# A change to a kernel

A Trainium2 kernel in Tile. Each change is traced through the code before it is run; then its result is given, and at the end why.

## The inputs

From the reference program:

~~~python
D_MODEL = 2048
BATCH = 1
SEQ = 256
DEPTH = 1
MIX_WIDTH = D_MODEL
POOL_WIDTH = MIX_WIDTH // 2
POOL_WINDOWS = (2, 4, 8, 16)
POOL_GROUP = POOL_WIDTH // len(POOL_WINDOWS)
ATTN_WIDTH = MIX_WIDTH - POOL_WIDTH
HEAD_DIM = 128
N_HEADS = ATTN_WIDTH // HEAD_DIM
DILATED_PATTERNS = ((128, 1), (512, 4), (2048, 16))
MAX_WINDOW = max(w for w, _ in DILATED_PATTERNS)
Q_BLOCK = 128
IN_WIDTH = POOL_WIDTH + 3 * ATTN_WIDTH
D_FF = 4 * D_MODEL
NORM_EPS = 1e-6
N_BRANCH = 4
BRANCH_WIDTH = 512
EPS = 1e-6
N_MOD = 6
DA_HEADS = 4
DA_QK_DIM = 64
DA_V_DIM = 128
N_BUCKETS = 32
MAX_DISTANCE = 128
ML_HEADS = 4
ML_DIM = 128
ML_CONV = 4
GLA_HEADS = 4
GLA_DK = 64
GLA_DV = 128
GLA_RANK = 16
GLA_TAU = 16.0
CHUNK = 64
S5_CH = 16
S5_GROUPS = BRANCH_WIDTH // S5_CH
S5_STATE = 64
FFN_HIDDEN = -(-(8 * D_MODEL) // (3 * 256)) * 256
DA_QK_W = DA_HEADS * 2 * DA_QK_DIM
DA_V_W = DA_HEADS * DA_V_DIM
ML_W = ML_HEADS * ML_DIM
GLA_K_W = GLA_HEADS * GLA_DK
GLA_V_W = GLA_HEADS * GLA_DV
def setup_inputs(seed=0):
    out = dict(first_inputs(seed))
    for name, value in second_inputs(seed + 1).items():
        if name != "x":
            out[name + "_2"] = value
    return out
def setup_inputs(seed=0):
    import zlib
    import numpy as np
    out = dict(_drawn_inputs(seed))
    spreads = {}
    factors = {'ada_b_2': 3.315,
     'norm_g_2': 7.569,
     'gla_ba_2': 6.012,
     's5_a_re_2': 64.0,
     's5_a_im_2': 64.0,
     's5_log_dt_2': 64.0,
     's5_b_re_2': 64.0,
     's5_b_im_2': 64.0,
     's5_c_re_2': 64.0,
     's5_c_im_2': 64.0,
     's5_glu_b_2': 64.0,
     'b_gate_2': 36.443,
     'rel_bias_2': 7.784}
    for name, (base, spread) in spreads.items():
        noise = np.random.default_rng([zlib.crc32(name.encode()), seed]).standard_normal(out[name].shape)
        drawn = base * np.exp(spread * noise) if base else spread * noise
        out[name] = __import__('jax').numpy.asarray(drawn.astype(out[name].dtype))
    for name, factor in factors.items():
        out[name] = (out[name] * factor).astype(out[name].dtype)
    return out
~~~

## The kernel

This version passes the check below. Parts that the changes do not touch are left out, as marked.

~~~python
import math
from collections import deque
import numpy as np
import concourse.bass as bass
import concourse.tile as tile
from concourse import mybir
F32 = mybir.dt.float32
F32R = mybir.dt.float32r
U8 = mybir.dt.uint8
AF = mybir.ActivationFunctionType
ALU = mybir.AluOpType
AX = mybir.AxisListType
PSUM = bass.MemoryType.PSUM
# ... lines 14 to 19 stand in the diff
IN_ORDER = (("h", 0), ("u", 6), ("u", 7), ("h", 1), ("h", 2), ("u", 4), ("u", 5), ("h", 3), ("h", 4),
            ("u", 2), ("u", 3), ("h", 5), ("h", 6), ("h", 7), ("u", 0), ("u", 1))
BB = 16
LIMIT = 4.5
BIG = 1.0e30
MAGIC = 12582912.0
_COLS = {}
_n = 0
for _name, _w in (
    ("g_mix", 16), ("pool_scale", 8), ("pool_g", 8), ("attn_g", 8), ("g_mlp", 16), ("g_fin", 16),
# ... lines 30 to 41 left out
def build(tc, I, out, dbg=None, stop=None):
    nc = tc.nc
    V, S, G, E = nc.vector, nc.scalar, nc.gpsimd, nc.tensor
    dbg = dbg or {}
    queued = {"V": 0.0, "A": 0.0}
# ... lines 47 to 51 left out
    def note(e, o, ns):
        queued[e] += (70 if e == "V" else 190) * 1e-3 + free_size(o) * ns * 1e-3
    def act(o, i, f=AF.Identity, scale=1.0, bias=0.0, accum=None):
        if f == AF.Identity and isinstance(bias, float) and bias == 0.0 and isinstance(scale, float):
            f = AF.Copy
        kw = {} if accum is None else {"accum_out": accum}
        S.activation(out=o, in_=i, func=f, scale=scale, bias=bias, **kw)
        note("A", o, 0.833)
    def stt(o, a, s, b, op0, op1, accum=None, eng=None):
        kw = {} if accum is None else {"accum_out": accum}
        (eng or V).scalar_tensor_tensor(out=o, in0=a, scalar=s, in1=b, op0=op0, op1=op1, **kw)
        if eng is None:
            note("V", o, 1.04)
    def tt(o, a, b, op, eng=None):
        (eng or V).tensor_tensor(out=o, in0=a, in1=b, op=op)
        if eng is None:
            note("V", o, 1.04)
    def ts(o, a, s1, op0, s2=None, op1=None, eng=None):
        if op1 is None:
            (eng or V).tensor_scalar(out=o, in0=a, scalar1=s1, scalar2=None, op0=op0)
        else:
            (eng or V).tensor_scalar(out=o, in0=a, scalar1=s1, scalar2=s2, op0=op0, op1=op1)
        if eng is None:
            note("V", o, 0.52)
    MUL, ADD, SUB, MAX, MIN = ALU.mult, ALU.add, ALU.subtract, ALU.max, ALU.min
# ... lines 77 to 79 left out
    base = tc.alloc_tile_pool(name="base", bufs=1, side="left")
    wraw = tc.alloc_tile_pool(name="wraw", bufs=RB, side="left")
    whl = tc.alloc_tile_pool(name="whl", bufs=HB, side="left")
    apool = tc.alloc_tile_pool(name="apool", bufs=16, side="left")
    psum = tc.alloc_tile_pool(name="psum", bufs=1, space=PSUM)
    rstack = []
    def rpool(name, bufs=1):
        p = tc.alloc_tile_pool(name=name, bufs=bufs, side="right", reuse_waits="tile")
        rstack.append(p)
        return p
# ... lines 90 to 93 left out
    def pmm():
        return psum.tile([P, 512], F32, tag="mm", name="mm", bufs=4)
    def psd():
        return psum.tile([P, 512], F32, tag="sd", name="sd", bufs=3)
    def psy():
        return psum.tile([P, 512], F32, tag="sy", name="sy", bufs=1)
    cols = base.tile([P, NCOL], F32, tag="cols", name="cols")
    kc = base.tile([P, NKC], F32, tag="kc", name="kc")
    ones = base.tile([P, 1], F32, tag="ones", name="ones")
    mod = base.tile([P, 96], F32, tag="mod", name="mod")
# ... lines 104 to 108 left out
    def col(name, k=0, n=1):
        c = _COLS[name] + k
        return cols[:, c:c + n]
    def small(tag, w, bufs=2):
        return base.tile([P, w], F32, tag=tag, name=tag, bufs=bufs)
    def sq_tile():
        return base.tile([P, T], F32, tag="sqt", name="sqt", bufs=3)
    def tmp_tile():
        return base.tile([P, T], F32, tag="tmpt", name="tmpt", bufs=3)
    def row_tile(tag):
        return base.tile([P, T], F32, tag=tag, name=tag, bufs=1)
    def atile():
        return apool.tile([P, 512], F32R, tag="A", name="A")
    def split_hi(dst, src, g=None):
        act(dst[:, 0:T], src, scale=1.0 if g is None else g)
    def split_lo(dst, src, g=None):
# ... lines 125 to 128 left out
    def split(dst, src, g=None):
        split_hi(dst, src, g)
        split_lo(dst, src, g)
    class Ssq:
        def __init__(self, tag):
            self.acc = row_tile(tag)
            self.first = True
        def square(self, src, scale=1.0):
            if self.first:
                self.first = False
                act(self.acc, src, AF.Square, scale=scale)
                return lambda: None
            q = sq_tile()
            act(q, src, AF.Square, scale=scale)
            return lambda: tt(self.acc, self.acc, q, ADD)
        def add(self, src, scale=1.0):
            self.square(src, scale)()
    def token_sums(acc, name):
        ps = psd()
        for h in range(2):
            E.matmul(ps[:, h:h + 1], acc[:, h * 128:(h + 1) * 128], ones[:, 0:1], start=True, stop=True)
        return ps
    def rstd(ps, n, w=2, eps=1e-6, tag="rstd"):
        c = small(tag, w)
        ts(c, ps[:, 0:w], 1.0 / n, MUL, eps, ADD)
        act(c, c, AF.Sqrt)
        V.reciprocal(out=c, in_=c)
        return c
    def preload(f):
        act(small("pre", 1), ones, f)
    def bcast(c, dst=None):
        ps = psd()
        for h in range(2):
            E.matmul(ps[:, h * 128:(h + 1) * 128], c[:, h:h + 1].to_broadcast([P, P]), ident, start=True, stop=True)
        if dst is None:
            return ps[:, 0:T]
        act(dst, ps[:, 0:T])
    class Unit:
        def __init__(self, w, nb, mm, fin=None, start=None):
            self.w, self.nb, self.mm, self.fin, self.start = w, nb, mm, fin, start
            self.hi = self.lo = None
            self.urgent = False
    groups = []
    seq = []
    def group(units, phases=None, before=None):
        groups.append((units, phases or [list(range(units[0].nb))], before))
    state = {"dma": 0, "hi": 0, "lo": 0, "done": 0}
    raws = {}
    def issue_dma():
        while state["dma"] < len(seq) and state["dma"] < state["lo"] + RB:
            u = seq[state["dma"]]
            r = wraw.tile([P, 2048], F32, tag="raw", name="raw")
# ... lines 181 to 183 left out
    def pump_hi(most=99):
        while most and state["hi"] < state["dma"] and state["hi"] < state["done"] + HB:
# ... lines 186 to 188 left out
            u.hi = whl.tile([P, 2048], F32R, tag="hi", name="hi")
            act(u.hi[:, 0:w], raws[state["hi"]][:, 0:w])
            state["hi"] += 1
    def pump_lo():
        while state["lo"] < state["hi"]:
# ... lines 194 to 196 left out
            tt(u.lo[:, 0:w], raws.pop(state["lo"])[:, 0:w], u.hi[:, 0:w].bitcast(F32), SUB)
# ... lines 198 to 201 left out
    done = set()
    laters = []
    nexts = []
    def spawn(gen, prio=5):
        clock[1] += 1
        tasks.append([prio, clock[1], gen, 0])
        tasks.sort(key=lambda t: t[:2])
    def slot(force=False):
        clock[0] += 1
        for t in list(tasks):
            if t[3] > clock[0]:
                continue
            if not force and (queued["V"] > LIMIT or queued["A"] > LIMIT):
                break
            try:
                t[3] = clock[0] + (next(t[2]) or 1)
            except StopIteration:
                tasks.remove(t)
    def until(name):
        while name not in done:
            slot(True)
    def drain():
        while tasks:
            slot(True)
    def settle():
        while laters:
            laters.pop(0)()
    def follow():
        now = list(nexts)
        nexts.clear()
        for f in now:
            f()
    def pe_time(us):
        for e in queued:
            queued[e] = max(0.0, queued[e] - us)
    lstack = []
    def run_group(g):
        units, phases, before = g
        if before:
            before()
        for pi, ks in enumerate(phases):
            last = pi == len(phases) - 1
            for u in units:
                if pi == 0 and u.start:
                    u.start(u)
                u.mm(u, ks)
                pe_time(5.25 * len(ks) / 16)
                if last:
                    state["done"] += 1
                    if not u.urgent:
                        pump_hi()
                    follow()
                    if u.fin:
                        u.fin(u)
                    if u.urgent:
                        settle()
                        pump_hi()
                    pump_lo()
# ... lines 260 to 271 stand in the diff
            u.count = 0
        def mm(u, ks):
            for j in ks:
                mm3(u.ps[:, 0:T], u, j, xs[j], u.count == 0, u.count == nb - 1)
                u.count += 1
# ... lines 277 to 282 stand in the diff
            if u.q == 0:
                shared["ps"] = [pmm(), pmm()]
        def mm(u, ks):
            for kk in range(4):
                j = u.q * 4 + kk
                wh = u.hi[:, kk * 512:(kk + 1) * 512]
                wl = u.lo[:, kk * 512:(kk + 1) * 512]
                for t in range(2):
                    xh = xs[j][:, t * 128:(t + 1) * 128]
                    xl = xs[j][:, T + t * 128:T + (t + 1) * 128]
                    ps = shared["ps"][t]
                    E.matmul(ps, xh, wh, start=(j == 0), stop=False)
                    E.matmul(ps, xh, wl, start=False, stop=False)
                    E.matmul(ps, xl, wh, start=False, stop=(j == 15))
        us = []
        for q in range(4):
            u = Unit(ws[q], 16, mm, (lambda u: fin(shared["ps"])) if q == 3 else None, start)
            u.q = q
            us.append(u)
        return us
    wm = I["wm"]
    wi = [0]
    def nextw():
        wi[0] += 1
        return wm[wi[0] - 1]
    env = {}
    X1 = [None] * 16
    XO = [None] * 16
    XM = [None] * 16
    def v_fin(g):
        def fin(pss):
            until("stats")
            for t in range(2):
                act(env["v1"][:, t, g * 512:(g + 1) * 512], pss[t], scale=env["r1c"][:, t:t + 1])
        return fin
    for g in range(2):
        for u in swapped([nextw() for _ in range(4)], X1, v_fin(g)):
            group([u])
    def u_fin(m):
        def fin(ps):
            if m % 2 == 0:
                env["u"] = env["mwork"].tile([P, 2, T], F32, tag="u", name="u", bufs=2)
            tt(env["u"][:, m % 2, :], ps, env["r1b"], MUL)
            if m % 2 == 1:
                spawn(pool_mix(m // 2, env["u"]), 4)
        return fin
    def pool_mix(g, u):
# ... lines 330 to 335 left out
        while step < w:
# ... lines 337 to 346 left out
        ps = psd()
# ... lines 348 to 368 left out
        def fin(ps):
            until("r1b")
            env["q"] = env["awork"].tile([P, T], F32, tag="q", name="q", bufs=2)
            stt(env["q"], ps, 128.0 ** -0.5, env["r1b"], MUL, MUL)
        return fin
    def k_fin(h):
        def fin(ps):
            k = env["awork"].tile([P, T], F32, tag="k", name="k", bufs=2)
            tt(k, ps, env["r1b"], MUL)
            spawn(dil_head(h, env["q"], k), 3)
# ... lines 379 to 381 left out
        ps = psd()
# ... lines 383 to 397 left out
        V.reciprocal(out=dn, in_=dn)
# ... lines 399 to 430 left out
    def wo_unit(m):
        def start(u):
            ps = pmm()
            ps2 = psy() if m == 0 else pmm() if m == 1 else ps
            u.ps = [ps[:, 0:T], ps2[:, T:2 * T]]
            u.n = [0, 0]
        def mm(u, ks):
            for j in ks:
                until(f"pool{j // 2}" if j < 8 else f"head{j - 8}")
                i = j // 8
                mm3(u.ps[i], u, j, XO[j], u.n[i] == 0, u.n[i] == 7)
                u.n[i] += 1
# ... lines 443 to 461 left out
        u.urgent = m >= 14
# ... lines 463 to 468 left out
    us = [wo_unit(m) for m in range(16)]
# ... lines 470 to 472 left out
    FF = [None] * 16
    def up_fin(c, j):
        def fin(ps):
            until("mlp_r")
            z = tmp_tile()
            tt(z, ps, env["r1b"], MUL)
            stt(z, z, 0.0, z, MAX, MUL)
            FF[j] = env["bp"].tile([P, 512], F32R, tag="B", name="B", bufs=BB)
            split_hi(FF[j], z)
            laters.append(lambda: split_lo(FF[j], z))
        return fin
    def down_fin(c, m):
        def fin(ps):
            x = env["x"][:, m, :]
            tt(x, x, ps, ADD)
            if c == 3:
                laters.append(env["ssq_f"].square(x))
                laters.append(env["ssq_g"].square(x, col("g_fin", m)))
        return fin
    LATE = [list(range(14)), [14, 15]]
    for c in range(4):
        us = [dense(nextw(), XM, up_fin(c, j), urgent=j >= 14) for j in range(16)]
        if c == 0:
            group(us[0:2], LATE)
            us = us[2:]
        for u in us:
            group([u])
        us = [dense(nextw(), FF, down_fin(c, m), urgent=c == 3 and m == 15) for m in range(16)]
        group(us[0:2], LATE)
        for u in us[2:]:
            group([u])
    n_block1 = len(groups)
    H = [None] * 16
# ... lines 506 to 508 left out
    def copy_fin(key, tag, scale=1.0, after=None):
        def fin(ps):
            proj[key] = pj(tag)
            act(proj[key], ps, scale=scale)
            if after:
                after()
        return fin
    def silu2_fin(key, tag):
        def fin(ps):
            t = tmp_tile()
            act(t, ps, AF.Tanh, scale=0.5)
            proj[key] = pj(tag)
            stt(proj[key], t, 1.0, ps, ADD, MUL)
        return fin
    def tanh_fin(key, tag, after=None):
        def fin(ps):
            proj[key] = pj(tag)
            act(proj[key], ps, AF.Tanh, scale=0.5)
            if after:
                after()
        return fin
    def conv_fin(key, tag, tile_i, s):
        def fin(ps):
            y = tmp_tile()
            act(y, ps, scale=col("conv", 24 + tile_i))
            proj[key] = pj(tag)
            def taps():
                for j in (2, 1, 0):
                    d = 3 - j
                    stt(y[:, d:T], ps[:, 0:T - d], col("conv", j * 8 + tile_i), y[:, d:T], MUL, ADD)
                nexts.append(silu)
            def silu():
                t = tmp_tile()
                act(t, y, AF.Tanh, scale=0.5)
                ts(y, y, 0.5 * s, MUL)
                stt(proj[key], t, 1.0, y, ADD, MUL)
            laters.append(taps)
        return fin
    def vtok_fin(key, tag, ext=0):
        def fin(pss):
            w = 128 + ext
            v = env["pj"].tile([P, 2, 4, w], F32, tag=tag, name=tag, bufs=1)
            for t in range(2):
                act(v[:, t, :, 0:128], pss[t].rearrange("p (h d) -> p h d", d=128))
            if ext:
                V.memset(v[:, :, :, 128:w], 1.0)
# ... lines 555 to 575 stand in the diff
        group([dense(nextw(), H, silu2_fin(("gr", j), f"pc{4 + j}"))], None, start_d if j == 0 else None)
    for j in range(4):
        group([dense(nextw(), H, conv_fin(("mq", j), f"pb{j}", j, 1.0))])
    for j in range(4):
        group([dense(nextw(), H, conv_fin(("mk", j), f"pb{4 + j}", 4 + j, 128.0 ** -0.5))])
    for u in swapped([nextw() for _ in range(4)], H, vtok_fin("mv", "pvb", 2)):
        group([u])
    for j in range(4):
        group([dense(nextw(), H, tanh_fin(("mo", j), f"pb{8 + j}"))])
    def start_b():
        done.add("b_in")
    def before_a():
        until("c_out")
    for j in range(4):
        group([dense(nextw(), H, copy_fin(("dq", j), f"pc{j}", 0.125))], None, before_a if j == 0 else None)
    for j in range(4):
        group([dense(nextw(), H, copy_fin(("dk", j), f"pc{4 + j}"))], None, start_b if j == 0 else None)
    for u in swapped([nextw() for _ in range(4)], H, vtok_fin("dv", "pv")):
        group([u])
    def start_a():
        done.add("a_in")
    def chain(*fs):
        for f in fs:
            yield from f()
    outs = {}
    ready = {}
    class Work:
        def __init__(self, name):
            self.pool = rpool(name)
        def __call__(self, tag, shape, bufs=1, dt=F32):
            return self.pool.tile(shape, dt, tag=tag, name=tag, bufs=bufs)
        def end(self):
            rfree(self.pool)
    def otile():
        return env["op"].tile([P, 2048], F32R, tag="O", name="O", bufs=1)
    def logsig(x, e):
        act(e, x, AF.Abs)
        act(e, e, AF.Exp, scale=-1.0)
        act(e, e, AF.Ln, bias=1.0)
        stt(x, x, 0.0, e, MIN, SUB)
    def head_scale(ss, gain):
        ts(ss, ss, 1.0 / 128.0, MUL, 1e-6, ADD)
        yield
        act(ss, ss, AF.Sqrt)
        V.reciprocal(out=ss, in_=ss)
        ts(ss, ss, gain, MUL)
    def back(key):
        y, mulkey = ready[key]
        o4 = otile()
# ... lines 625 to 646 left out
    def gla():
# ... lines 648 to 657 left out
        ps = psd()
# ... lines 659 to 664 left out
        ks = [wk("gk", [P, 2, T], 2) for _ in range(2)]
        for i in range(2):
            for m in range(2):
                G.tensor_copy(out=qs[i][:, m], in_=proj[("gq", m)])
                G.tensor_copy(out=ks[i][:, m], in_=proj[("gk", m)])
# ... lines 670 to 760 left out
    def mlstm():
# ... lines 762 to 764 left out
        sm = proj["sm"]
# ... lines 766 to 777 left out
        act(rh, rh, AF.Exp, scale=-1.0)
        yield 2
        ps = psd()
# ... lines 781 to 829 left out
    def diffattn():
# ... lines 831 to 865 left out
        def head(h, bias):
# ... lines 867 to 869 left out
            for m in range(2):
                o = 64 * m
                ps = psd()
# ... lines 873 to 875 left out
                mx = small("mx", 2, 4)
                V.tensor_tensor_reduce(s[:, 0:128], ps[:, 0:128], bias[:, 0:128], 1.0, -3.0e38, ADD, MAX, mx[:, 0:1])
                V.tensor_tensor_reduce(s[:, 128:384], ps[:, 128:384], bias[:, 128:384], 1.0, -3.0e38, ADD, MAX, mx[:, 1:2])
                note("V", s, 1.6)
                ts(mx, mx, -1.0, MUL)
# ... lines 881 to 887 left out
            V.reciprocal(out=dn, in_=dn)
            ts(dn[:, 2:4], dn[:, 2:4], nl, MUL)
            for c0, c1, t in ((0, 128, 0), (128, 384, 1)):
                ts(pr[1][:, c0:c1], pr[1][:, c0:c1], dn[:, 2 + t:3 + t], MUL)
                stt(pr[0][:, c0:c1], pr[0][:, c0:c1], dn[:, t:t + 1], pr[1][:, c0:c1], MUL, ADD)
            yield 2
            pt = psd()
# ... lines 895 to 899 left out
            op = psd()
# ... lines 901 to 903 left out
            for t in range(2):
                sq = sq_tile()
                act(sq[:, 0:128], op[:, t * 128:(t + 1) * 128], AF.Square, accum=ss[:, t * 4 + h:t * 4 + h + 1])
            act(dv[:, :, h, :], op[:, 0:T].rearrange("p (t d) -> p t d", d=128))
            done.add(f"da{h}")
        for h in range(4):
            if h >= 2:
                while f"da{h - 2}" not in done:
                    yield
            bias = nxt
            spawn(head(h, bias), 5)
# ... lines 915 to 918 left out
        while not all(f"da{h}" in done for h in range(4)):
            yield
        yield from head_scale(ss, 0.8)
        dd = dv.rearrange("p t h d -> p (t h) d")
        tt(dd, dd, ss.unsqueeze(2).to_broadcast([P, 8, 128]), MUL)
        wk.end()
# ... lines 925 to 930 stand in the diff
        act(w["dt"], ldt, AF.Exp)
        tt(w["t1"], w["dt"], are, MUL)
        act(w["mag"], w["t1"], AF.Exp)
        tt(w["th"], w["dt"], aim, MUL)
        ts(w["k"], w["th"], 1.0 / (2 * math.pi), MUL, MAGIC, ADD)
        ts(w["k"], w["k"], -MAGIC, ADD)
# ... lines 937 to 939 left out
        for c in (c1, c2, c3):
            stt(w["th"], w["k"], -c, w["th"], MUL, ADD)
        ts(w["th"], w["th"], 3.1415925, MIN, -3.1415925, MAX)
        ts(w["rho"], w["th"], 1.0 / (2 * math.pi), MUL)
        ts(w["rhi"], w["rho"], MAGIC / 4096.0, ADD)
        ts(w["rhi"], w["rhi"], -MAGIC / 4096.0, ADD)
        for i, c in enumerate((c1, c2, c3)):
            stt(w["t1"], w["rhi"], -c, w["th"] if i == 0 else w["t1"], MUL, ADD)
        ts(w["rlo"], w["t1"], 1.0 / (2 * math.pi), MUL)
        yield
        act(w["t1"], w["th"], AF.Sin)
        act(w["t2"], w["th"], AF.Sin, scale=0.5)
        tt(w["abi"], w["t1"], w["mag"], MUL)
        tt(w["t2"], w["t2"], w["t2"], MUL)
        ts(w["t2"], w["t2"], -2.0, MUL, 1.0, ADD)
        tt(w["abr"], w["t2"], w["mag"], MUL)
        ts(w["abr"], w["abr"], -1.0, ADD)
# ... lines 957 to 959 left out
        V.reciprocal(out=w["rd"], in_=w["t1"])
# ... lines 961 to 966 left out
        tt(w["t1"], w["t1"], w["t2"], SUB)
# ... lines 968 to 970 left out
        for i in range(2):
            G.memset(bbd[i], 0.0)
        z2 = []
        def table(s):
            f = wk("s_f", [P, T])
            kk = wk("s_k", [P, T])
            act(kk, iota, scale=w["rho"][:, s:s + 1], bias=MAGIC)
            yield
            tab = tabs[s] = wk("s_tab", [P, 2, T], 2)
            ts(kk, kk, -MAGIC, ADD)
            stt(f, iota, w["rhi"][:, s:s + 1], kk, MUL, SUB)
            stt(f, iota, w["rlo"][:, s:s + 1], f, MUL, ADD)
            ts(f, f, 0.5, MIN, -0.5, MAX)
# ... lines 984 to 991 left out
        for ut in range(4):
            us = slice(4 * ut, 4 * ut + 4)
# ... lines 994 to 1018 left out
            for r in range(4):
# ... lines 1020 to 1036 left out
                for i in range(2):
                    V.tensor_tensor_scan(t1[:, i], mg, t3[:, i], 0.0, MUL, ADD)
                    note("V", t1[:, i], 2.1)
# ... lines 1040 to 1044 left out
                tt(t1[:, 0], t2[:, 0], t2[:, 1], SUB)
# ... lines 1046 to 1053 left out
            stt(y, u, col("s5_d", ut), yp[:, 0:T], MUL, ADD)
            yield
            g = wk("s_k", [P, T])
            act(g, y, AF.Square)
            ts(g, g, 0.044715, MUL, 1.0, ADD)
            tt(g, g, y, MUL)
            yield
            act(g, g, AF.Tanh, scale=math.sqrt(2.0 / math.pi))
            stt(u, g, 1.0, y, ADD, MUL)
# ... lines 1063 to 1065 left out
        ts(hb, col("glu_b", 0, 4), 0.5, MUL)
        gates = []
        for m in range(4):
# ... lines 1069 to 1071 left out
            ps = psd()
# ... lines 1073 to 1077 left out
            act(t, ps[:, 0:T], AF.Tanh, scale=0.25, bias=hb[:, m:m + 1])
            gates.append(t)
        yield
        for m in range(4):
            stt(z2[m], gates[m], 1.0, z2[m], ADD, MUL)
        done.add("d_ready")
        ready["d"] = (z2, None)
    B2 = [None] * 16
    gt = {}
    def gate_fin(i, m):
        def fin(ps):
            t = env["tp"].tile([P, T], F32, tag="gt", name="gt", bufs=4)
            act(t, ps, AF.Tanh, scale=0.5, bias=hbg[:, i * 16 + m:i * 16 + m + 1])
# ... lines 1091 to 1097 stand in the diff
            pass
        def mm(u, ks):
            xs = outs[key]
            for mi in range(4):
                m = m0 + mi
                ps = pmm()
                for k in range(4):
                    mm3(ps[:, 0:T], u, mi * 4 + k, xs[k], k == 0, k == 3)
                mg = env["mg"][:, m, :]
                if pi == 0:
                    stt(mg, gt[m], 1.0, ps[:, 0:T], ADD, MUL)
                else:
                    t = tmp_tile()
                    stt(t, gt[m], 1.0, ps[:, 0:T], ADD, MUL)
                    tt(mg, mg, t, ADD)
                if pi == 3:
                    nexts.append(lambda m=m, mg=mg: b2_split(m, mg))
        return Unit(nextw(), 16, mm, None, start)
    def before_pass(pi, key):
        def f():
            if pi == 0:
                start_a()
            else:
                until(key + "_ready")
                spawn(back(key), 1)
        return f
    def before_branch(pi, key):
        def f():
            until(key + "_out")
            if pi == 0:
                mgp = tc.alloc_tile_pool(name="mgp", bufs=1, side="left", reuse_waits="tile")
                lstack.append(mgp)
                env["mg"] = mgp.tile([P, 16, T], F32, tag="mg", name="mg")
            if pi == 3:
                env["end_branches"]()
        return f
    ORDER = (("c", 2), ("b", 1), ("a", 0), ("d", 3))
    for pi, (key, bi) in enumerate(ORDER):
        for mq in range(4):
            for mi in range(4):
                m = mq * 4 + mi
                group([dense(nextw(), H, gate_fin(bi, m))], None, before_pass(pi, key) if m == 0 else None)
            group([branch_unit(pi, key, mq * 4)], None, before_branch(pi, key) if mq == 0 else None)
    def mix_fin(m):
        def fin(ps):
            f = env["ssq_x"].square(ps)
            act(env["mg"][:, m, :], ps, scale=env["s1"][:, m:m + 1])
            laters.append(f)
        return fin
    n_mix = len(groups)
    us = [dense(nextw(), B2, mix_fin(m), urgent=m == 15) for m in range(16)]
    def before_mix():
        env["start_mix"]()
    group(us[0:2], LATE, before_mix)
    for u in us[2:]:
# ... lines 1153 to 1169 stand in the diff
    def ffo_fin(c, m):
        def fin(ps):
            f = env["mg"][:, m, :]
            if c == 0:
                act(f, ps)
            else:
                tt(f, f, ps, ADD)
            if c == 2:
                g = env["ssq_x"].square(f)
                act(f, f, scale=env["c3"][:, m:m + 1])
                laters.append(g)
        return fin
    def before_ffn():
        env["start_ffn"]()
    wf = I["wf"]
# ... lines 1185 to 1195 stand in the diff
        late = [list(range(n - 2)), [n - 2, n - 1]]
        group(us[0:2], late)
        for u in us[2:]:
            group([u])
    assert wi[0] == wm.shape[0], (wi[0], wm.shape)
    for units, phases, before in groups:
        for u in units:
            seq.append(u)
    def ada(tile, bufs, n0, n1, name, gaps=(1,)):
        ts_ = []
        at = [n0]
        lag = bufs - 1
        def take():
            t = ts_.pop(0)
            stt(t, t, 1.0, env["cs"], MUL, MUL, accum=mod[:, at[0]:at[0] + 1])
            at[0] += 1
        while "cs" not in done:
            yield
        for n in range(n0, n1 + max(lag, 1)):
# ... lines 1215 to 1217 left out
            if n < n1:
                ts_.append(tile())
                nc.sync.dma_start(out=ts_[-1], in_=I["ada"][n])
# ... lines 1221 to 1223 left out
        done.add(name)
    def make_cs(pool):
        env["cs"] = pool.tile([P, 2048], F32, tag="cs", name="cs")
        nc.sync.dma_start(out=env["cs"], in_=I["c"].to_broadcast([P, 2048]))
        def silu():
            yield 4
            act(env["cs"], env["cs"], AF.Silu)
            done.add("cs")
        done.discard("cs")
        spawn(silu())
    env["dram"] = tc.alloc_tile_pool(name="dram", bufs=1, space=DRAM)
    with tc.manual_schedule():
        xin = I["x"]
        nc.sync.dma_start(out=cols, in_=I["cols"])
        xp = tc.alloc_tile_pool(name="xp", bufs=1, side="left", reuse_waits="tile")
        lstack.extend([base, wraw, whl, apool, xp])
        x0 = env["x"] = xp.tile([P, 16, T], F32, tag="x", name="x")
        bp = rpool("bp")
        env["bp"] = bp
        x0p = rpool("x0p")
# ... lines 1244 to 1248 left out
        V.memset(ones, 1.0)
        ts(hbg, col("b_gate", 0, 64), 0.5, MUL)
# ... lines 1251 to 1267 left out
        env["r1b"] = row_tile("r1b")
        def first_stats():
# ... lines 1270 to 1282 left out
            done.add("stats")
            yield
            bcast(env["r1c"], env["r1b"])
            done.add("r1b")
        spawn(first_stats(), 0)
        env["ssq_p"] = Ssq("ssqp")
        env["ssq_a"] = Ssq("ssqa")
        for j in range(16):
            XO[j] = bp.tile([P, 512], F32R, tag="B", name="B", bufs=BB)
        cur = [0]
        def run_until(n):
            while cur[0] < n:
                run_group(groups[cur[0]])
                cur[0] += 1
        def finish():
            while rstack:
                rfree(rstack[-1])
            for p in reversed(lstack):
                p.release()
            psum.release()
            env["dram"].release()
        run_until(32)
# ... lines 1305 to 1311 left out
        env["ssq_m"] = Ssq("ssqm")
        run_until(46)
        rfree(env["mwork"])
        rfree(env["awork"])
        adap = rpool("adap")
        make_cs(adap)
        spawn(ada(lambda: adap.tile([P, 2048], F32, tag="ada", name="ada", bufs=3), 3, 0, 80, "ada", (2, 1)), 9)
        env["ssq_f"] = Ssq("ssqp")
        env["ssq_g"] = Ssq("ssqa")
        run_until(n_block1 - 6)
        until("ada")
        rfree(adap)
        ab = mod[:, 0:80]
        tt(ab, ab, col("ada_b", 0, 80), ADD)
        s0 = small("s0", 16, 1)
        ts(s0, mod[:, 16:32], 1.0, ADD)
        tt(s0, s0, col("g_fin", 0, 16), MUL)
        tt(s0, s0, col("ng", 0, 16), MUL)
        s1 = small("s1", 16, 1)
        tt(s1, mod[:, 32:48], col("ng", 16, 16), MUL)
        env["s1"] = s1
# ... lines 1333 to 1381 stand in the diff
            rfree(pjp)
            cs2 = rpool("cs2")
            make_cs(cs2)
            b2 = env["bp2"] = tc.alloc_tile_pool(name="bp2", bufs=1, side="left", reuse_waits="tile")
            lstack.append(b2)
        def start_mix():
            follow()
            xp2 = rpool("xp2")
            env["x"] = xp2.tile([P, 16, T], F32, tag="x2", name="x2")
            for i in range(4):
# ... lines 1392 to 1415 stand in the diff
        env["end_branches"], env["start_mix"], env["start_ffn"] = end_branches, start_mix, start_ffn
        if stop == "branch":
            run_until(n_mix)
            drain()
            dump("mg", env["mg"])
            return finish()
        run_until(len(groups) - 24)
        until("ada3")
        tt(mod[:, 80:96], mod[:, 80:96], col("ada_b", 80, 16), ADD)
        c3 = env["c3"] = small("c3", 16, 1)
        tt(c3, mod[:, 80:96], col("ng", 48, 16), MUL)
        run_until(len(groups) - 1)
        preload(AF.Sqrt)
        run_until(len(groups))
        drain()
        rb = bcast(rstd(token_sums(env["ssq_x"].acc, "x"), 2048.0))
        x, mg = env["x"], env["mg"]
        for k in range(16):
            tt(mg[:, k], mg[:, k], rb, MUL)
# ... lines 1435 to 1446 left out
def _constants():
# ... lines 1448 to 1470 left out
    j, tt = p[:, None], p[None, :]
    for lv, half in enumerate((64, 32, 16, 8, 4, 2, 1)):
# ... lines 1473 to 1589 left out
~~~

## The check

Each version is built for the chip and then run in the instruction-level simulator with its race detector on. The run must end, and the outputs must be finite and agree with the reference within bounds. A version can fail by a data race, a semaphore race, a deadlock, NaN or inf, wrong values, a read of memory that it has not written, or a refusal by the build. The simulator fills memory that was never written with NaN and refuses most reads of bytes that still belong to an earlier tile. Tile gives a tile its slot at its first write; tiles of one tag take their slots in the order in which the code first writes them, while other ready work may be reordered; a deadlock over slots is found when the kernel is built.

## Change 1, to the kernel above

~~~diff
--- before.py
+++ after.py
@@ -14,6 +14,7 @@
 DRAM = bass.MemoryType.DRAM
 P = 128
 T = 256
+ZT = 258
 KT = 16
 RB = 3
 HB = 3
@@ -260,12 +261,12 @@
                     settle()
                 if len(ks) >= 8 or last and len(phases) > 3:
                     slot()
-    def mm3(ps, u, j, x, start, stop):
+    def mm3(ps, u, j, x, start, stop, n=T):
         wh = u.hi[:, j * 128:(j + 1) * 128]
         wl = u.lo[:, j * 128:(j + 1) * 128]
-        E.matmul(ps, wh, x[:, 0:T], start=start, stop=False)
-        E.matmul(ps, wh, x[:, T:2 * T], start=False, stop=False)
-        E.matmul(ps, wl, x[:, 0:T], start=False, stop=stop)
+        E.matmul(ps, wh, x[:, 0:n], start=start, stop=False)
+        E.matmul(ps, wh, x[:, n:2 * n], start=False, stop=False)
+        E.matmul(ps, wl, x[:, 0:n], start=False, stop=stop)
     def dense(w, xs, fin, nb=KT, urgent=False):
         def start(u):
             u.ps = pmm()
@@ -277,6 +278,38 @@
         u = Unit(w, nb, mm, lambda u: fin(u.ps[:, 0:T]), start)
         u.urgent = urgent
         return u
+    ahead = {"row": None, "fins": []}
+    def dense_ahead(w, zs, fin):
+        def start(u):
+            u.ps = pmm()
+        def mm(u, ks):
+            for j in ks:
+                mm3(u.ps[:, 0:ZT], u, j, zs[j], j == 0, j == 15, ZT)
+        def end(u):
+            def normed():
+                c = small("zc", 1, 3)
+                ts(c, u.ps[:, T:T + 1], 1.0, MUL)
+                z = tmp_tile()
+                tt(z, u.ps[:, 0:T], ahead["row"], MUL)
+                ts(z, z, c, ADD)
+                fin(z)
+            if ahead["row"] is None:
+                ahead["fins"].append(normed)
+            else:
+                normed()
+        return Unit(w, KT, mm, end, start)
+    def norm_known(row):
+        ahead["row"] = row
+        for f in ahead["fins"]:
+            f()
+        ahead["fins"].clear()
+    def shift_columns(z, shift):
+        b = shift.to_broadcast([P, 2])
+        G.tensor_copy(out=z[:, T:ZT], in_=b)
+        tt(z[:, ZT + T:2 * ZT], b, z[:, T:ZT].bitcast(F32), SUB, G)
+    def scaled_split(z, src, g):
+        act(z[:, 0:T], src, scale=g)
+        stt(z[:, ZT:ZT + T], src, g, z[:, 0:T].bitcast(F32), MUL, SUB)
     def swapped(ws, xs, fin):
         shared = {}
         def start(u):
@@ -555,21 +588,18 @@
             proj[key] = v
         return fin
     OUTER = [[k] for k in range(16)]
-    units2 = [dense(nextw(), H, copy_fin("sm", "sm"))]
-    for j in range(2):
-        units2.append(dense(nextw(), H, copy_fin(("gk", j), f"pc{j}")))
-    for j in range(2):
-        units2.append(dense(nextw(), H, copy_fin(("gq", j), f"pc{2 + j}", 0.125)))
-    group(units2[0:2], OUTER)
-    for u in units2[2:]:
-        group([u])
-    def start_c():
-        env["s5work"] = Work("s5")
-        spawn(chain(gla, mlstm, diffattn), 5)
+    Z1 = [None] * 16
+    N_AHEAD = 6
+    units2 = [("sm", "sm", 1.0), (("gk", 0), "pc0", 1.0), (("gk", 1), "pc1", 1.0),
+              (("gq", 0), "pc2", 0.125), (("gq", 1), "pc3", 0.125)]
+    units2 += [(("s5u", j), f"s5u{j}", 1.0) for j in range(4)]
+    for i, (key, tag, scale) in enumerate(units2):
+        if i < N_AHEAD:
+            group([dense_ahead(nextw(), Z1, copy_fin(key, tag, scale))])
+        else:
+            group([dense(nextw(), H, copy_fin(key, tag, scale))], None, (lambda: env["end_ahead"]()) if i == N_AHEAD else None)
     def start_d():
         spawn(s5(), 6)
-    for j in range(4):
-        group([dense(nextw(), H, copy_fin(("s5u", j), f"s5u{j}"))], None, start_c if j == 0 else None)
     for u in swapped([nextw() for _ in range(4)], H, vtok_fin("gv", "pv")):
         group([u])
     for j in range(4):
@@ -925,6 +955,8 @@
         done.add("a_ready")
         ready["a"] = (dv, None)
     def s5():
+        while "spilled" not in done:
+            yield
         wk = env["s5work"]
         are, aim, ldt = col("a_re", 0, 16), col("a_im", 0, 16), col("log_dt", 0, 16)
         w = {n: wk("s_" + n, [P, 16]) for n in ("dt", "mag", "th", "k", "t1", "t2", "rho", "rhi", "rlo", "abr", "abi", "fr", "fi", "rd")}
@@ -1091,7 +1123,7 @@
             gt[m] = t
         return fin
     def b2_split(m, mg):
-        B2[m] = env["bp2"].tile([P, 512], F32R, tag="B2", name="B2", bufs=BB)
+        B2[m] = env["bp2"].tile([P, 2 * ZT], F32R, tag="B2", name="B2", bufs=BB)
         split(B2[m], mg, 0.5)
     def branch_unit(pi, key, m0):
         def start(u):
@@ -1153,17 +1185,23 @@
         group([u], None, (lambda: env["before_last_mix"]()) if u is us[15] else None)
     H2 = [None] * 16
     F2 = [None] * 16
+    Z2 = [None] * 16
     def ffa_fin(j):
         def fin(ps):
             t = env["tp"].tile([P, T], F32, tag="gt", name="gt", bufs=4)
             act(t, ps, AF.Silu)
             gt["a"] = t
         return fin
-    def ffg_fin(j):
+    def ffg_fin(c, j):
         def fin(ps):
             z = tmp_tile()
             tt(z, gt["a"], ps, MUL)
-            F2[j] = env["bp2"].tile([P, 512], F32R, tag="B2", name="B2", bufs=BB)
+            if c == 0 and j < 4:
+                if j == 0:
+                    env["f2"] = otile()
+                F2[j] = env["f2"][:, 512 * j:512 * j + 512]
+            else:
+                F2[j] = env["bp2"].tile([P, 2 * ZT], F32R, tag="B2", name="B2", bufs=BB)
             split_hi(F2[j], z)
             laters.append(lambda: split_lo(F2[j], z))
         return fin
@@ -1185,11 +1223,17 @@
     for c, n in enumerate((16, 16, 12)):
         us = []
         for j in range(n):
-            us.append(dense(nextw(), H2, ffa_fin(j)))
-            us.append(dense(nextw(), H2, ffg_fin(j), urgent=j >= n - 2))
+            for fin in (ffa_fin(j), ffg_fin(c, j)):
+                if c == 0 and len(us) < N_AHEAD:
+                    us.append(dense_ahead(nextw(), Z2, fin))
+                else:
+                    us.append(dense(nextw(), H2, fin, urgent=j >= n - 2 and len(us) % 2 == 1))
         if c == 0:
             group(us[0:2], OUTER, before_ffn)
-            us = us[2:]
+            for u in us[2:N_AHEAD]:
+                group([u])
+            group([us[N_AHEAD]], None, lambda: env["end_ahead2"]())
+            us = us[N_AHEAD + 1:]
         for u in us:
             group([u])
         us = [dense(nextw() if n == 16 else wf[m], F2, ffo_fin(c, m), nb=n, urgent=c == 2 and m == 15) for m in range(16)]
@@ -1333,49 +1377,79 @@
         s2 = small("s2", 16, 1)
         ts(s2, mod[:, 64:80], 1.0, ADD)
         tt(s2, s2, col("ng", 32, 16), MUL)
-        run_until(n_block1 - 1)
-        preload(AF.Sqrt)
-        run_until(n_block1)
+        x = env["x"]
+        zp = tc.alloc_tile_pool(name="zp", bufs=1, side="left", reuse_waits="tile")
+        lstack.append(zp)
+        z1 = zp.tile([P, 16, 2 * ZT], F32R, tag="z", name="z")
+        nz = 0
+        for i in range(6):
+            run_until(n_block1 - 5 + i)
+            for k in range(nz, min(nz + 3, 11 + i)):
+                Z1[k] = z1[:, k]
+                shift_columns(Z1[k], mod[:, k:k + 1])
+                scaled_split(Z1[k], x[:, k], s0[:, k:k + 1])
+                nz += 1
+            if i == 4:
+                preload(AF.Sqrt)
+        assert nz == 16
         if stop == "mlp":
             dump("dx", env["x"])
             dump("dmod", mod[:, 0:80])
             return finish()
-        ps = psd()
-        for i, n in enumerate(("ssq_f", "ssq_g")):
-            for h in range(2):
-                E.matmul(ps[:, 2 * i + h:2 * i + h + 1], env[n].acc[:, h * 128:(h + 1) * 128], ones[:, 0:1], start=True, stop=True)
-        rc = small("rc", 4)
-        ts(rc, ps[:, 0:4], 1.0 / 2048.0, MUL)
-        ts(rc[:, 0:2], rc[:, 0:2], 1e-6, ADD)
-        stt(rc[:, 2:4], rc[:, 0:2], 1e-6, rc[:, 2:4], MUL, ADD)
-        act(rc, rc, AF.Sqrt)
-        V.reciprocal(out=rc, in_=rc)
-        rr = bcast(rc[:, 2:4])
-        x = env["x"]
         def modulate(dst, k, src, s, shift, rb):
             z = tmp_tile()
             stt(z, src, s[:, k:k + 1], rb, MUL, MUL)
             act(dst[:, 0:T], z, bias=mod[:, shift + k:shift + k + 1])
             stt(dst[:, T:], z, mod[:, shift + k:shift + k + 1], dst[:, 0:T].bitcast(F32), ADD, SUB)
-        for k in range(16):
-            H[k] = atile()
-            modulate(H[k], k, x[:, k], s0, 0, rr)
         rfree(bp)
         env["tp"] = rpool("tp")
-        op = env["op"] = rpool("op")
         pjp = env["pj"] = rpool("pjp")
         x2d = env["dram"].tile([P, 16, T], F32, tag="x2d", name="x2d")
-        def spill():
+        def into_block2():
+            ps = psd()
+            for i, n in enumerate(("ssq_f", "ssq_g")):
+                for h in range(2):
+                    E.matmul(ps[:, 2 * i + h:2 * i + h + 1], env[n].acc[:, h * 128:(h + 1) * 128], ones[:, 0:1], start=True, stop=True)
+            rc = small("rc", 4)
+            ts(rc, ps[:, 0:4], 1.0 / 2048.0, MUL)
+            ts(rc[:, 0:2], rc[:, 0:2], 1e-6, ADD)
+            stt(rc[:, 2:4], rc[:, 0:2], 1e-6, rc[:, 2:4], MUL, ADD)
+            yield
+            act(rc, rc, AF.Sqrt)
+            V.reciprocal(out=rc, in_=rc)
+            yield
+            row = row_tile("ssqa")
+            bcast(rc[:, 2:4], row)
             bcast(rc[:, 0:2], env["r1b"])
-            yield
+            norm_known(row)
+            for k in range(16):
+                H[k] = atile()
+                modulate(H[k], k, x[:, k], s0, 0, row)
+                if k in (5, 10):
+                    yield
+            done.add("H")
+            for k in range(16):
+                tt(x[:, k], x[:, k], env["r1b"], MUL, G)
+                ts(x[:, k], x[:, k], col("g_fin", k), MUL, eng=G)
+            while "ahead" not in done:
+                yield
+            yield
+            lstack.pop().release()
             for i in range(4):
-                for k in range(4 * i, 4 * i + 4):
-                    stt(x[:, k], x[:, k], col("g_fin", k), env["r1b"], MUL, MUL)
                 nc.sync.dma_start(out=x2d[:, 4 * i:4 * i + 4], in_=x[:, 4 * i:4 * i + 4])
-                yield
+            yield 2
             lstack.pop().release()
+            op = env["op"] = tc.alloc_tile_pool(name="op", bufs=1, side="left", reuse_waits="tile")
+            lstack.append(op)
+            env["s5work"] = Work("s5")
             done.add("spilled")
-        spawn(spill(), 0)
+        def end_ahead():
+            until("H")
+            done.add("ahead")
+            ahead["row"] = None
+        env["end_ahead"] = end_ahead
+        spawn(into_block2(), 0)
+        spawn(chain(gla, mlstm, diffattn), 5)
         def end_branches():
             drain()
             env["s5work"].end()
@@ -1392,24 +1466,37 @@
                 nc.sync.dma_start(out=env["x"][:, 4 * i:4 * i + 4], in_=x2d[:, 4 * i:4 * i + 4])
             env["ssq_x"] = Ssq("ssqm")
         def start_ffn():
-            spawn(ada(lambda: otile().bitcast(F32), 1, 80, 96, "ada3", (4,)), 9)
             rb = bcast(rstd(token_sums(env["ssq_x"].acc, "x"), 2048.0))
             x, mg = env["x"], env["mg"]
-            sq = Ssq("ssqp")
-            pend = []
+            acc = row_tile("ssqp")
             for k in range(16):
+                Z2[k] = env["bp2"].tile([P, 2 * ZT], F32R, tag="B2", name="B2", bufs=BB)
+                shift_columns(Z2[k], mod[:, 48 + k:49 + k])
                 tt(mg[:, k], mg[:, k], rb, MUL)
                 tt(x[:, k], x[:, k], mg[:, k], ADD)
-                pend.append(sq.square(x[:, k]))
-                if k >= 2:
-                    pend.pop(0)()
-            for f in pend:
-                f()
-            rb = bcast(rstd(token_sums(sq.acc, "x"), 2048.0))
-            for k in range(16):
-                H2[k] = atile()
-                modulate(H2[k], k, x[:, k], s2, 48, rb)
+                scaled_split(Z2[k], x[:, k], s2[:, k:k + 1])
+                q = acc if k == 0 else sq_tile()
+                act(q, x[:, k], AF.Square)
+                if k:
+                    tt(acc, acc, q, ADD, G)
             env["ssq_x"] = Ssq("ssqm")
+            def into_ffn():
+                c = rstd(token_sums(acc, "x"), 2048.0)
+                yield
+                row = row_tile("ssqa")
+                bcast(c, row)
+                norm_known(row)
+                for k in range(16):
+                    H2[k] = atile()
+                    modulate(H2[k], k, x[:, k], s2, 48, row)
+                    if k in (5, 10):
+                        yield
+                done.add("H2")
+            spawn(into_ffn(), 0)
+        def end_ahead2():
+            until("H2")
+            spawn(ada(lambda: otile().bitcast(F32), 1, 80, 96, "ada3", (3,)), 9)
+        env["end_ahead2"] = end_ahead2
         def before_last_mix():
             preload(AF.Sqrt)
         env["before_last_mix"] = before_last_mix
~~~

### Trace

1. Hunks in order.
- `ZT = 258`. `mm3` gains `n`, which sets the moving width and where the low half starts.
- `dense_ahead`, `norm_known`, `shift_columns`, `scaled_split`: units that multiply an unnormalised operand plus two shift columns. PSUM tag `mm` (4 banks) is held until `ahead["row"]` is known. New small tag `zc`, 3 slots.
- Block 2 opens with nine units, six of them ahead. `start_c` goes.
- `s5` waits on `spilled`.
- `B2` tiles widen from 512 to 516 columns.
- `ffg_fin(c, j)`: for `c == 0 and j < 4`, F2 is a slice of an `otile()` (tag `O`, `bufs=1`).
- FFN chunk 0: six units ahead, then `end_ahead2`.
- Transition: pool `zp`, `into_block2`, `op` moved to the left side, `chain(gla, ...)` spawned earlier.
- `start_ffn`: Z2 in `B2`, `into_ffn`; the `ada3` spawn moves to `end_ahead2` with gap 3.

2. Does the widened matmul read written bytes and fit a bank? Moving reads are columns 0:258 and 258:516. `scaled_split` writes 0:256 and 258:514; `shift_columns` writes 256:258 and 514:516. All 516 are covered. The output is 258 fp32 = 1032 bytes, inside one 2 KiB bank. The shift product sits in column 256, and `normed` reads `u.ps[:, T:T + 1]`, which is column 256. The arithmetic gives row·W(xs) + W·shift, as wanted.

3. Is each x[:, k] final when it is split? The last down chunk has 15 groups, the first holding m=0 and 1. At i=0 `run_until(n_block1 - 5)` leaves m=0..10 done, and k=0..2 is split. At i=3 m=0..13 are done, k=9..11. At i=5 all are done, k=15. `nz` reaches 16, so the assert holds.

4. Can the six ahead units exhaust the four `mm` banks? Units 0 to 3 hold all four until `norm_known`. `into_block2` has priority 0 and is stepped in the slot after each unit. After unit 0: sums, first yield. After unit 1: Sqrt and reciprocal, second yield. After unit 2: `bcast` and `norm_known(row)`, so three banks get their readers before unit 4 starts. Could the `queued` limit delay this? Per unit A takes about 1.9 for `hi` and V about 2.2 for `lo`, against a credit of 5.25, so 4.5 is not met, and two slots would have to be lost. The FFN has a two-step shape plus the `OUTER` group of two, which makes 16 phases with a slot on the last. There `into_ffn` steps after units 0-1 and after unit 2, where `norm_known` runs. That fits as well.

5. Does `chain(gla, ...)` now start before its inputs? `gla` reads `proj[("gq", m)]`, and its opening lines are left out. The printed lines do not settle it. `Work("s5")` is created just before `done.add("spilled")`, after all six ahead projections.

6. Left-pool order: `lstack` ends in xp, zp. `into_block2` pops zp after `ahead`, then xp after the spill DMAs, then adds `op`. mgp and bp2 come later. The stack order holds. The space total cannot be formed: NCOL and NKC are left out. `zp` is 16·516·4 = 33024 bytes, close to the 32768 of the freed `adap`. `split_lo` is left out, so its bounds against a 516-column tile are not visible.

7. `B2` slots in the FFN: Z2 takes all 16. F2 for j=0..2 is produced from ahead units while Z2 is held, hence the `otile`. j=4 comes after the last Z2 reader, so slot 0 is free by then. This part closes.

8. What else uses tag `O` while `env["f2"]` lives? `otile` is `env["op"].tile(..., tag="O", ..., bufs=1)`, a single slot. `ffg_fin(0, 0)` calls it, and f2 gets its slot at the first `split_hi`, within `norm_known`. Slices 0 to 2 are written in the ahead stretch, slice 3 at unit 7. Its readers are the chunk 0 down units, `dense(..., F2, ffo_fin(c, m), nb=n)`, all 16 of them; the last one (m=15) reads F2[0..3] too. The slot is free only after that matmul.

9. Who asks for the slot next? `end_ahead2`, run before unit 6, does `spawn(ada(lambda: otile().bitcast(F32), 1, 80, 96, "ada3", (3,)), 9)`. `cs` was loaded under `cs2` long before, so the first loop does not hold it. In the first trip n=80: `ts_.append(tile())`, then `nc.sync.dma_start(out=ts_[-1], ...)`. That DMA is the first write of the second `O` tile. From unit 6 to the end of the chunk 0 up units there are 26 slots, so the first DMA comes before any down unit is emitted. The exact yield lines are left out, but none is altered by this change, and the printed flags contain no signal for the end of chunk 0.

10. Does the wait only delay, or does it close a cycle? With `bufs=1`, `lag` is 0, so each row's `take()` must come before or with the next trip. `take` is `stt(t, t, 1.0, env["cs"], ...)`, on VectorE. The order is manual, and the Trainium skill's PSUM page states that the VectorE queue is strict FIFO. So the stt for row 80 stands in VectorE's queue about three units after its DMA, before the products `tt(z, gt["a"], ps, MUL)` of later j.
- The stt waits for the row 80 DMA.
- The DMA waits for the release of f2.
- The release waits for down units m=0..15.
- Those read F2[4..15], most of which come from VectorE instructions behind the stt.
- Down weights also need `pump_lo`, a VectorE `tt` behind it.
The cycle closes whichever queue carries the weights. Should the weight DMAs share `nc.sync`, it closes there too.

11. Could the old code have had this? There F2 lay entirely in `B2`, and `O` had no holder during the FFN besides `ada3`; the last `outs` tile was read out before the mix. The overlap is new. Could a full `queued` push `ada3` past chunk 0? About 2.3 on A and 3 on V per unit stays under 4.5, so slots do run the task.

12. Remaining places: `ssqa` is reused after its sums were emitted, and `ssqp` likewise. GpSimd touches only SBUF operands in the new lines. The new `G` accumulation into `acc` follows ordinary tile dependences.

13. Weighing: the gla opening, `split_lo` and space are unseen and carry some doubt. The single `O` slot, held by f2 until the down units while `ada3` asks for it earlier and VectorE waits behind it, is a cycle on the printed lines. Forecast: a slot deadlock, found when the kernel is built.

Verdict before the run: it deadlocks (chance of passing: 10 in 100).

### Result

The version deadlocked.

~~~text
DeadlockException: Deadlock detected!
Tile mm_21294 (needed by I-21295, InstMatmult from kernel.py::267) is waiting for a slot of tag 'mm' (without tag= or offset=, a tile's tag is its name) of pool 'psum' (bufs=4); all of that tag's slots are held by mm_21074, mm_21078, mm_21184, mm_21239.
Tile hi_21343 (needed by I-21344, InstActivation from kernel.py::59) is waiting for a slot of tag 'hi' (without tag= or offset=, a tile's tag is its name) of pool 'whl' (bufs=3); all of that tag's slots are held by hi_21178, hi_21233, hi_21288.
Tile raw_21347 (needed by I-21348, InstDMACopy from kernel.py::182) is waiting for a slot of tag 'raw' (without tag= or offset=, a tile's tag is its name) of pool 'wraw' (bufs=3); all of that tag's slots are held by raw_21182, raw_21237, raw_21292.
If the tiles on a line above must be live at the same time, raise bufs= for their tag or give some of them another tag.
  line 1672, in kernel: with tile.TileContext(nc) as tc:
~~~

## Trying a fix

The matmul on line 267, in `mm3`, waits for a fifth `mm` tile. mm_21074 and mm_21078 lie four apart, as in the two-unit `OUTER` group of the FFN; mm_21184, mm_21239 and mm_21294 follow 55 apart, likely 48 matmuls and the weight steps alone. So `into_ffn` emitted nothing. `start_ffn` notes about 16.1 on V and 12.9 on A; a unit drains V by about 3, so with the mix's leftovers V stays above `LIMIT`. The sums of `into_ffn` then stand behind unit 4 on TensorE, while its bank waits for `norm_known`. The `hi` and `raw` lines follow from that. A repair can emit `norm_known` before a fifth bank; `dense_ahead`'s `start` covers both stretches. Separately, `ada3` asks for f2's single `O` slot before the chunk 0 down units, so it must start after them.

~~~diff
--- before.py
+++ after.py
@@ -282,4 +282,7 @@
     def dense_ahead(w, zs, fin):
         def start(u):
+            if len(ahead["fins"]) == 4:
+                while ahead["row"] is None:
+                    slot(True)
             u.ps = pmm()
         def mm(u, ks):
@@ -1236,5 +1239,5 @@
             us = us[N_AHEAD + 1:]
         for u in us:
-            group([u])
+            group([u], None, (lambda: env["start_ada3"]()) if c == 1 and u is us[0] else None)
         us = [dense(nextw() if n == 16 else wf[m], F2, ffo_fin(c, m), nb=n, urgent=c == 2 and m == 15) for m in range(16)]
         late = [list(range(n - 2)), [n - 2, n - 1]]
@@ -1496,5 +1499,7 @@
         def end_ahead2():
             until("H2")
+        def start_ada3():
             spawn(ada(lambda: otile().bitcast(F32), 1, 80, 96, "ada3", (3,)), 9)
+        env["start_ada3"] = start_ada3
         env["end_ahead2"] = end_ahead2
         def before_last_mix():
~~~

With four deferred units, the forced slots put the sums, the broadcast and the four readers ahead of the fifth unit, so a bank comes free. Two pending low halves then hold two of three `tmpt` slots, and one remains for `modulate`. `ada3` now finds every reader of f2 already emitted, and `until("ada3")` still forces its end before chunk 2's down units. No space is added. Left-out lines of `ada` and the never-reached numeric comparison carry the remaining risk. Chance of passing: 80 in 100.

The patched version passed the check.

The run confirms that no slot deadlock remains and that the outputs agree with the reference; the patched version was not run on a chip. The patch cures the fault: `norm_known` now precedes the fifth request in both stretches. It gives up the throttle at that unit and the overlap of `ada3` with chunk 0. No run kept the early `ada3` spawn beside the new `start`, so the cycle over tag `O` is not proven, nor that `ada3` had to move.

## Why change 1 failed

The rule comes from `slot`: without `force` it breaks while `queued` exceeds `LIMIT`, whatever a task's priority, so priority 0 promises no step before the next unit. Under `tc.manual_schedule()` each engine keeps the order in which the code issues its instructions, so a release that depends on an instruction behind the waiter on the same engine never comes. Before the change `start_ffn` computed `rb` inline, and `fin` read each unit's bank as soon as that unit ended.

On a chip. The build stops while the instructions are being ordered, so no program exists and nothing reaches a chip.

The trace in hindsight. The outcome was reached by a wrong cause: steps 9, 10 and 13 blame tag `O`, which the message does not name.

Step 4 asked the right question and closed it falsely. "so 4.5 is not met" is reckoned for block 2 and counts little beyond the per-unit refill; carried over to the FFN, it omits what `start_ffn` itself puts on `queued`. "That fits as well" is false: no `into_ffn` instruction stands before mm_21294. Step 4 also counts one step of `into_ffn` for the first pair, but `slot()` stands inside `for u in units`, so the last phase of that group calls it twice.

Steps 9 and 10 rest partly on left-out yield lines. The runs do not settle their cycle: the failing build names no tile of tag `O`, and the patched version removes the overlap by spawning `ada` at chunk 1's first unit. The doubts about the `gla` opening, `split_lo` and space are settled for the patched version, which leaves those lines alone and passed.

To carry over. When a unit holds a slot until a background task supplies what its reader needs, add up the load already on the throttle gating that task, and check that the task's releasing step is emitted before the unit that asks for one slot too many.
